# A change to a kernel

A Trainium2 kernel in Tile. Each change is traced through the code before it is run; then its result is given, and at the end why.

## The inputs

From the reference program:

~~~python
D_MODEL = 1024
BATCH = 1
SEQ = 1024
DEPTH = 1
DEC_BATCH = 8
DEC_SEQ = 4
PAST_LEN = 8192
PAGE_SIZE = 128
MLSTM_WIDTH = D_MODEL // 2
MLSTM_HEADS = 4
MLSTM_DH = MLSTM_WIDTH // MLSTM_HEADS
MLSTM_CHUNK = 64
SGU_WIDTH = D_MODEL // 4
SGU_HEADS = 4
SGU_DH = SGU_WIDTH // SGU_HEADS
SGU_CHUNK = 128
POOL_WIDTH = D_MODEL - MLSTM_WIDTH - SGU_WIDTH
POOL_WINDOWS = (2, 4, 8, 16)
POOL_GROUPS = len(POOL_WINDOWS)
POOL_DG = POOL_WIDTH // POOL_GROUPS
POOL_BUF = max(POOL_WINDOWS) - 1
PEER_HEADS = 8
PEER_NKEYS = 128
PEER_EXPERTS = PEER_NKEYS ** 2
PEER_TOPK = 16
PEER_DQ = 256
PEER_DK = PEER_DQ // 2
PEER_BLOCK = 128
ALPHA = (2 * DEPTH) ** 0.25
BETA = (8 * DEPTH) ** -0.25
LN_EPS = 1e-5
IN_COLS = 4 * MLSTM_WIDTH + 2 * MLSTM_HEADS + 2 * SGU_WIDTH + POOL_WIDTH
IN_SPLITS = [int(s) for s in np.cumsum([MLSTM_WIDTH] * 4 + [2 * MLSTM_HEADS] + [SGU_WIDTH] * 2 + [POOL_WIDTH])[:-1]]
kernel_name = 'hymba_mlstm_sgu_pool_peer_deepnorm_step'
~~~

The reference program's inputs, by name, type and shape:

~~~text
x_prompt: float32 [1, 1024, 1024]
x_sample: float32 [8, 4, 1024]
state_mlstm_C: float32 [1, 8, 4, 128, 128]
state_mlstm_n: float32 [1, 8, 4, 128]
state_mlstm_m: float32 [1, 8, 4]
state_pool: float32 [1, 8, 15, 256]
c_prompt: float32 [1, 1024]
c_sample: float32 [8, 1024]
w_ada: float32 [1, 1024, 6144]
b_ada: float32 [1, 6144]
w_in: float32 [1, 1024, 2824]
b_gate: float32 [1, 8]
mh_g: float32 [1, 512]
sgu_g: float32 [1, 256]
sgu_b: float32 [1, 256]
w_s: float32 [1, 4, 128, 128]
b_s: float32 [1, 4, 128]
w_pool: float32 [1, 4, 64, 64]
pool_scale: float32 [1, 256]
w_o: float32 [1, 1024, 1024]
ln1_g: float32 [1, 1024]
ln1_b: float32 [1, 1024]
w_pq: float32 [1, 1024, 2048]
peer_keys: float32 [1, 8, 2, 128, 128]
peer_u: float32 [1, 16384, 1024]
peer_v: float32 [1, 16384, 1024]
ln2_g: float32 [1, 1024]
ln2_b: float32 [1, 1024]
~~~

## The kernel

This version passes the check below. Parts that the changes do not touch are left out, as marked.

~~~python
from contextlib import ExitStack
import concourse.bass as bass
import concourse.tile as tile
from concourse import mybir
from concourse._compat import with_exitstack
F32 = mybir.dt.float32
F16 = mybir.dt.float16
BF16 = mybir.dt.bfloat16
I32 = mybir.dt.int32
U32 = mybir.dt.uint32
U16 = mybir.dt.uint16
AF = mybir.ActivationFunctionType
ALU = mybir.AluOpType
AX = mybir.AxisListType
P = 128
D = 1024
KD = D // P
NT = 8
NS = 32
NB = 8
H = 4
DH = 128
EPS = 1e-5
ALPHA = 2.0 ** 0.25
FAR = 1.0e4
LOW = -3.0e38
BUFS = {"ws": 5, "x": 2, "s": 6, "h": 8, "w": 3, "t": 4, D: 1, D // 2: 2}
LAG = 4
AHEAD = {"g_mixed": 1000, "g_routed": 1000, "g_even": 1000, "g_odd": 1000}
SPLIT = 1
LATE = 0
HOLD = {}
AHEAD_S, AHEAD_U, AHEAD_V, AHEAD_F = 2000, 2000, 2000, 4000
NORM, NORM4, KWA, MHA = 0, 0, 0, 0
PHASES = (
    (None, {"g_main": 1.0, "g_even": 0.7, "g_odd": 0.7, "g_mixed": 0.5, "g_routed": 0.5, "g_gather": 0.7}),
    (("routed", 0), {"g_main": 1.0, "g_even": 0.6, "g_odd": 0.6, "g_mixed": 0.6, "g_routed": 0.6, "g_gather": 0.5}),
    ("build", {"g_gates": 0.7, "g_even": 0.5, "g_odd": 0.5, "g_mixed": 0.5, "g_routed": 0.5, "g_gather": 0.7}),
    ("late", {"g_gather": 0.8}),
)
NROW = 5
MB = 2.78
GATHERED = (0, 1, 6, 7, NT)
DENSE = (2, 3, 4, 5)
PASSES = [0, 1], [2, 3, 4, 5, 6, 7, 8]
FRONT = [0, 1], [2, 3], [4, 5], [6]
BACK = [7, NT],
ND = len(DENSE) * P
TB = 32
BB = 16
NL = 6
PRE = [4 * g + 3 for g in range(32)]
GROUP = 4
SW, SU, SV, SG_, SC = 2.0 ** 8, 2.0 ** 8, 2.0 ** 6, 2.0 ** 12, 0.25
CANDS = [(j, 16 // (j + 1)) for j in range(16)]
NCAND = sum(n for _, n in CANDS)
def _cand_blocks():
    blocks, o, j = [], 0, 0
    while j < 16:
        w = 16 // (j + 1)
        n = 1
        while j + n < 16 and 16 // (j + n + 1) == w:
            n += 1
        blocks.append((j, n, w, o))
        o += n * w
        j += n
    return blocks
@with_exitstack
def kernel_body(ctx: ExitStack, tc: tile.TileContext, A, O):
    nc = tc.nc
    mm, tr = nc.tensor.matmul, nc.tensor.transpose
    V, S = nc.vector, nc.scalar
    small = ctx.enter_context(tc.tile_pool(name="small", bufs=1))
    dram = ctx.enter_context(tc.tile_pool(name="dram", bufs=1, space=bass.MemoryType.DRAM))
    psum = ctx.enter_context(tc.tile_pool(name="psum", bufs=1, space=bass.MemoryType.PSUM))
    class Scope:
        def __init__(self, name, side=None):
            self.cm = tc.tile_pool(name=name, bufs=1, side=side)
            self.pool = self.cm.__enter__()
        def close(self):
            self.cm.__exit__(None, None, None)
        def tile(self, name, shape, dtype=F32, bufs=1, tag=None):
            return self.pool.tile(list(shape), dtype, name=name, tag=tag or name, bufs=bufs)
    cur = {"front": Scope("front"), "proj": Scope("proj"), "rows": Scope("rows", "right")}
    def fin(name, n=D):
        if "fin" in cur:
            return cur["fin"].tile(name, (P, n), F32, BUFS[n], f"fin{n}")
        return xslab(name, (P, n)) if n == D else stream(name, (P, n))
    def run(*parts):
# ... lines 90 to 92 left out
        late = False
        while parts:
            if "late" in ready and not late:
                late = True
                now = max(busy)
                for x in parts:
                    x[0] = now if x[2].__name__ == "g_gather" else now + LATE
            p = min(x for x in parts if x[3] is None or x[3] in ready)
            if p[3] is not None:
                p[0], p[3] = max(p[0], now), None
            now = p[0]
            ahead = AHEAD.get(p[2].__name__, 0)
            tc.cur_priority -= ahead
            c = next(p[2], "end")
            tc.cur_priority += ahead
            if c == "end":
                parts.remove(p)
            elif c[0] == "wait":
                p[3] = c[1]
            else:
                end = now
                for e in range(3):
                    if c[e]:
                        busy[e] = max(busy[e], now) + c[e]
                        end = max(end, busy[e])
                p[0] += (end - now) * next(w for k, w in reversed(PHASES) if k is None or k in ready).get(p[2].__name__, 1.0)
    def xslab(name, shape=(P, D), dtype=F32):
        return cur["front"].tile(name, shape, dtype, BUFS["x"], "x")
    def slab(name, shape=(P, D), dtype=F32):
        return cur["front"].tile(name, shape, dtype, BUFS["s"], "s")
    def stream(name, shape=(P, D)):
        return cur["front"].tile(name, shape, F32, BUFS["ws"], "ws")
    def half(name, shape=(P, 528), dtype=F32):
        return cur["front"].tile(name, shape, dtype, BUFS["h"], "h")
    W = {}
    def bank(name, shape=(P, 512)):
        return psum.tile(list(shape), F32, name=name, tag="f", bufs=5)
    def keep(name, shape, dtype=F32, bufs=1):
        return small.tile(list(shape), dtype, name=name, tag=name, bufs=bufs)
    def work(name, shape, dtype=F32, bufs=1):
        return cur["front"].tile(name, shape, dtype, bufs)
    def load(name, src, dtype=F32, alloc=None):
        t = (alloc or work)(name, src.shape, dtype)
        nc.sync.dma_start(t, src)
        return t
    ada_d = dram.tile([9, 6 * D], F32, name="ada_d")
    ycat_d = dram.tile([NT + 1, P, KD, P], F32, name="ycat_d")
    G_d = dram.tile([ND // TB, P, P, TB], F32, name="G_d")
    qkvo_d = dram.tile([NT + 1, P, 4, 512], F32, name="qkvo_d")
    sd_d = dram.tile([max(len(PRE), 1), P, ND], F32, name="sd_d")
    xd_d = dram.tile([len(DENSE), P, 2, KD, P], F16, name="xd_d")
    x1_d = dram.tile([NT + 1, P, D], F32, name="x1_d")
    x2_d = dram.tile([NT + 1, P, D], F32, name="x2_d")
# ... lines 146 to 151 left out
    V.tensor_scalar(ce, ce, 1.0, None, op0=ALU.add)
# ... lines 153 to 155 left out
    GB = keep("GB", [P, 2, KD])
    held = {}
    def g_ada(bi):
        cols = [c0 + e for c0 in ((0, 1024), (3072, 2048), (4096, 5120))[bi] for e in (0, 512)]
        ps = bank("ps_ada")
        ab = held[bi] = stream("adab", (P, 512))
        for q in range(4):
            nc.sync.dma_start(ab[32 * q:32 * q + 32, :], A["b_ada"][0:1, cols[q]:cols[q] + 512].to_broadcast([32, 512]))
        if bi == 2:
            gb = stream("ln1", (P, 2, 512))
            for e, nm in enumerate(("ln1_g", "ln1_b")):
                for q in range(2):
                    nc.sync.dma_start(gb[32 * q:32 * q + 32, e, :], A[nm][0:1, q * 512:q * 512 + 512].to_broadcast([32, 512]))
        for k in range(KD):
            w = []
            for j in range(2):
                s = slab("wada")
                nc.sync.dma_start(s, A["w_ada"][k * P:(k + 1) * P, cols[2 * j]:cols[2 * j] + 1024])
                w.append(s)
            for q in range(4):
                mm(ps[32 * q:32 * q + 32, :], lhsT=cT[:, k, :], rhs=w[q // 2][:, (q % 2) * 512:(q % 2) * 512 + 512],
                   start=(k == 0), stop=(k == KD - 1), skip_group_check=True)
            yield 1.2, 0, 1.05 * MB
        V.tensor_add(ab, ps, ab)
        def by_channel(b):
            pt = bank("ps_adaT", (P, 4, P))
            for j in range(4):
                tr(pt[:, j, :], b[:, j * P:(j + 1) * P], ident)
            return pt
        if bi == 0:
            V.tensor_scalar(ab[64:128, :], ab[64:128, :], 1.0, None, op0=ALU.add)
            S.activation(adaT, by_channel(ab).rearrange("p j (q c) -> p j q c", q=4)[:, :, :, 0:9], AF.Copy)
        elif bi == 2:
            sc, sh = ab[0:64, :], held[1][0:64, :]
            V.tensor_scalar(sc, sc, 1.0, None, op0=ALU.add)
            V.tensor_mul(gb[0:64, 1, :], gb[0:64, 1, :], sc)
            V.tensor_add(sh, sh, gb[0:64, 1, :])
            V.tensor_mul(sc, sc, gb[0:64, 0, :])
            for e, b in enumerate((ab, held[1])):
                pt = by_channel(b)
                for q in range(2):
                    V.tensor_copy(GB[:, e, 4 * q:4 * q + 4], pt[:, :, 32 * q])
                for q in range(4):
                    c0 = (2 - e) * 2048 + q * 512
                    nc.sync.dma_start(ada_d[0:9, c0:c0 + 512], b[32 * q:32 * q + 9, :])
            held.clear()
        ready.add(("ada", bi))
        yield 0.6, 0.6, 0
    def load_block(c0, w=512, split=True):
        kk = 2048 // w
        r = [[], []] if split else [[]]
        for i in range(0, KD, kk):
            if not split:
                u = cur["proj"].tile("w", (P, kk, w), F32, BUFS["w"])
                nc.sync.dma_start(u, A["w_in"][i * P:(i + kk) * P, c0:c0 + w].rearrange("(k p) c -> p k c", p=P))
                r[0] += [u[:, k, :] for k in range(kk)]
                continue
            u = cur["proj"].tile("w", (P, 2, kk, w), F16, BUFS["w"])
            for j in range(0, kk, kk // 2):
                f = slab("wf", (P, kk // 2, w))
                k0 = (i + j) * P
                nc.sync.dma_start(f, A["w_in"][k0:k0 + kk // 2 * P, c0:c0 + w].rearrange("(k p) c -> p k c", p=P))
                h = u[:, 0, j:j + kk // 2, :]
                S.activation(h, f, AF.Copy, scale=SW)
                V.scalar_tensor_tensor(out=u[:, 1, j:j + kk // 2, :], in0=f, scalar=SW, in1=h, op0=ALU.mult, op1=ALU.subtract)
            for e in range(2):
                r[e] += [u[:, e, k, :] for k in range(kk)]
        return r
    def product(out, t, w, cs=None):
        n = NS if t == NT else P
        ps = ((0, 0),) if len(w) == 1 else ((0, 0), (0, 1), (1, 0))
        for i, (a, b) in enumerate(ps):
            for k in range(KD):
                x = X_[t][a][:, k, :n]
                y = w[b][k] if cs is None else w[b][k][:, cs]
                mm(out, lhsT=x if cs is None else y, rhs=y if cs is None else x, start=(i + k == 0),
                   stop=(i == len(ps) - 1 and k == KD - 1))
    C = {}
    def load_consts():
        W["g"] = load("w_g", A["w_g"])
        for nm in ("bgT", "cmask", "cmask_s", "id4", "mhgT", "mneg_s", "keep_s", "bmask_s"):
            C[nm] = load(nm, A[nm])
        ones = C["ones"] = work("ones4", [4, P])
        V.memset(ones, 1.0)
        o1 = C["ones1"] = work("ones1", [P, 1])
        V.memset(o1, 1.0)
        V.memset(Cst, 0.0)
    def load_mix_consts():
        mt = cur["proj"].tile
        C["band"] = load("band", A["band0"], alloc=mt)
        for nm in ("bandp", "band_s", "bandb_s", "psT", "wpool", "wsT", "wsT_s"):
            C[nm] = load(nm, A[nm], alloc=mt)
        for nm in ("sgu_g", "sgu_b"):
            C[nm] = mt(nm, [P, 256])
            nc.sync.dma_start(C[nm], A[nm].to_broadcast([P, 256]))
        for nm, n in (("wsT", P), ("wsT_s", NS)):
            nc.gpsimd.affine_select(out=C[nm], in_=C[nm], pattern=[[0, 4], [1, n]], compare_op=ALU.is_ge, fill=0.0,
                                    base=0, channel_multiplier=-1)
        for nm, n in (("bs", P), ("bs_s", NS)):
            b = C[nm] = mt(nm, [P, 2, n])
            for e in range(2):
                for c in range(2):
                    nc.sync.dma_start(b[64 * e:64 * e + 64, c, :], A[nm][2 * c + e:2 * c + e + 1, :].to_broadcast([64, n]))
# ... lines 259 to 261 left out
    Y_ = {}
    top = {}
    ready = set()
    X_ = {}
    def modulated(t):
        n = NS if t == NT else P
        X = xslab("X", (P, KD, n))
# ... lines 269 to 285 left out
        if SPLIT or t not in PASSES[0]:
            d = cur["proj"].tile(f"X{t if t > 1 else 6 + t}", (P, 2, KD, n), F16)
            X_[t] = [d[:, 0], d[:, 1]]
            S.activation(d[:, 0], X, AF.Copy)
            V.tensor_sub(d[:, 1], X, d[:, 0])
    def rstd_of(mv, n, g, eps=EPS):
        v = mv[:n, :, 1]
        ve = keep("ve", [P, 4], bufs=2)[:n, :g]
        y = keep("vy", [P, 4], bufs=2)[:n, :g]
        y2 = keep("vy2", [P, 4], bufs=2)[:n, :g]
        V.tensor_scalar(ve, v, eps, None, op0=ALU.add)
        V.tensor_scalar(y.bitcast(I32), ve.bitcast(I32), 1, None, op0=ALU.arith_shift_right)
        V.tensor_scalar(y.bitcast(I32), y.bitcast(I32), -1.0, float(0x5F3759DF), op0=ALU.mult, op1=ALU.add)
        for i in range(3):
            V.tensor_mul(y2, y, y)
            V.tensor_mul(y2, y2, ve)
            V.tensor_scalar(y2, y2, -0.5, 1.5, op0=ALU.mult, op1=ALU.add)
            V.tensor_mul(v if i == 2 else y, y, y2)
    def heads(a):
        return a.rearrange("p (h c) -> p h c", h=H)
    def g_proj(t, j, w):
        n = NS if t == NT else P
        f = 1.0 / SW if SPLIT or t not in PASSES[0] else 1.0
        d = half("QKVO"[j]) if t == 0 else cur["proj"].tile("out", (P, 512), F32, 2)
        b = bank("pj")
# ... lines 311 to 332 left out
        else:
            nc.sync.dma_start(qkvo_d[t, :n, j, :], d[:n])
        if j >= 2:
            ready.add((("proj", "gate")[j - 2], t))
        yield 5.2 if SPLIT or t not in PASSES[0] else 6.9, 0, 0.25 * MB
    gates = work("gates", [P, NT + 1, 8])
    def g_rec(t):
        if t > 0:
            yield from wait(("state", t - 1))
        yield from wait(("proj", t))
        smp = t == NT
        n = NS if smp else P
        nb = NB if smp else 1
        L = n // nb
        if t == 0:
            qT, kT, VT = (held.pop((j, "qkvo")) for j in range(3))
            VT = heads(VT)
        else:
            qT, kT, VT = half("Q"), half("K"), half("VT", (P, H, 132))
# ... lines 352 to 361 left out
        R = work("rows", [4, 6, P], bufs=1)
        ri, lf, rb, ra, rm, t0 = (R[:, i, :n] for i in range(6))
        RT = work("rowsT", [4, 4, P], bufs=1)
# ... lines 365 to 368 left out
        S.activation(t0, t0, AF.Ln, bias=1.0)
        V.scalar_tensor_tensor(out=lf, in0=lf, scalar=0.0, in1=t0, op0=ALU.min, op1=ALU.subtract)
        yield 1.8, 0.3, 0.5 * MB
        kb = C["keep_s"] if smp else C["ones"]
        V.tensor_tensor_scan(out=rb, data0=kb[:, :n], data1=lf, initial=0.0, op0=ALU.mult, op1=ALU.add)
        V.tensor_sub(RT[:, 0, :n], ri, rb)
        seg = lambda a: a.rearrange("p (b i) -> p b i", b=nb)
        if t in m_prev:
            mp = m_prev[t]
# ... lines 378 to 392 left out
        S.activation(RT[:, 3, :n], t0, AF.Exp, scale=-1.0)
        V.tensor_tensor(out=seg(RT[:, 2, :n]), in0=mpb, in1=seg(rm), op=ALU.subtract)
        S.activation(RT[:, 2, :n], RT[:, 2, :n], AF.Exp)
        V.tensor_tensor(out=seg(RT[:, 1, :n]), in0=seg(RT[:, 0, :n]), in1=mend.to_broadcast([4, nb, L]), op=ALU.subtract)
        S.activation(RT[:, 1, :n], RT[:, 1, :n], AF.Exp)
        dec = work("dec", [4, nb] if smp else [4, 1], bufs=1) if not smp else work("dec_s", [4, nb])
        V.tensor_tensor(out=dec.unsqueeze(2), in0=mp.unsqueeze(2), in1=mend, op=ALU.subtract)
        S.activation(dec, dec, AF.Exp)
        mn = work("m_s" if smp else "m", [4, nb], bufs=2)
        V.tensor_tensor(out=mn.unsqueeze(2), in0=seg(rb)[:, :, L - 1:L], in1=mend, op=ALU.add)
        m_prev[t + 1] = mn
        dg = work("dg_s" if smp else "dg", [4, 4, nb], bufs=1)
        V.tensor_tensor(out=dg, in0=dec.unsqueeze(1).to_broadcast([4, 4, nb]),
                        in1=C["id4"].unsqueeze(2).to_broadcast([4, 4, nb]), op=ALU.mult)
# ... lines 407 to 415 left out
        TT = work("TT", [P, 4, 4], bufs=2)
# ... lines 417 to 420 left out
        WP = half("WP", (P, H, P))
        mk = C["cmask_s"] if smp else C["cmask"]
        for h in range(H):
            V.scalar_tensor_tensor(out=WP[:n, h, :n], in0=pM[:n, h, :n], scalar=TT[:n, 0, h:h + 1], in1=mk[:n, :n],
                                   op0=ALU.subtract, op1=ALU.max)
        S.activation(WP[:n, :, :n], WP[:n, :, :n], AF.Exp, scale=-1.0)
        yield 1.2, 3.2, 0
# ... lines 428 to 435 left out
        KW = half("KW", (P, 512))
# ... lines 437 to 443 left out
        HN = half("HN", (P, H, 132))
# ... lines 445 to 479 left out
        ready.add(("state", t))
        yield from wait(("gate", t))
        if t > 0:
            SG = half("SG")
            nc.sync.dma_start(SG[:n, 0:512], qkvo_d[t, :n, 3, :])
        else:
            SG = held.pop((3, "qkvo"))
        SG = SG[:n, 0:512]
        dn = work("dn", [P, 4], bufs=1)
        V.scalar_tensor_tensor(out=dn[:n], in0=HN[:n, :, 128], scalar=-1.0, in1=TT[:n, 3, :], op0=ALU.mult, op1=ALU.max)
        V.tensor_tensor(out=dn[:n], in0=dn[:n], in1=HN[:n, :, 128], op=ALU.max)
# ... lines 491 to 493 left out
        mv = keep("mv", [P, 4, 2], bufs=2)
# ... lines 495 to 503 left out
        V.tensor_tensor(out=HN[:n, :, 0:128], in0=HN[:n, :, 0:128], in1=SG.rearrange("p (h d) -> p h d", h=H), op=ALU.mult)
        yield 0, 3.8, 0
        Y = y_tile(t, 0)
# ... lines 507 to 516 left out
    def y_tile(t, h):
        if t == 0:
            if t not in Y_:
                Y_[t] = slab("Y", (P, KD, P))
            return Y_[t][:, 4 * h:4 * h + 4, :]
        return half("YA", (P, 4, P)) if h == 0 else heads(cur["proj"].tile("out", (P, 512), F32, 2))
    def y_done(t, h, Y):
        n = NS if t == NT else P
        if t > 0:
            nc.sync.dma_start(ycat_d[t, :, 4 * h:4 * h + 4, :n], Y[:, :, :n])
        ready.add(("y", t, h))
    def g_mixers(t, wvp, wu):
# ... lines 529 to 531 left out
        mt = cur["proj"].tile
# ... lines 533 to 536 left out
        yield 5.2 if SPLIT or t not in PASSES[0] else 6.9, 0, 0
        VN = mt("VN", [P, 4, 64])
        pv4 = pvp[:n, 0:256].rearrange("p (g d) -> p g d", g=4)
        st = keep("st", [P, 4, 6], bufs=2)
        mv = keep("mv", [P, 4, 2], bufs=2)
# ... lines 542 to 556 left out
        US = mt("US", [P, 2, P])
# ... lines 558 to 582 left out
        PL = mt("PL", [P, 2, P])
        S.activation(PL[:, :, :n], pp[:, :, :n], AF.Copy)
        yield 1.0, 0, 0
        Y = y_tile(t, 1)
        pb = bank("pb", (P, 2, P))
        ws = C["wsT_s"] if smp else C["wsT"]
# ... lines 589 to 594 left out
        py = bank("py", (P, 2, P))
# ... lines 596 to 599 left out
        V.tensor_tensor(out=Y[:, 2:4, :n], in0=py[:, :, :n], in1=C["psT"].unsqueeze(2).to_broadcast([P, 2, n]), op=ALU.mult)
        y_done(t, 1, Y)
        yield 0.9, 0.4, 0
    def g_state_s(qT, KW, VT, TT, HN, dg):
# ... lines 604 to 612 left out
        for h in range(H):
            CT = xslab("CT_s", (P, NB, P))
# ... lines 615 to 634 left out
        V.tensor_tensor(out=nq.rearrange("p h (b i) -> p h b i", b=NB),
                        in0=qT[:, :, :n].rearrange("p h (b i) -> p h b i", b=NB),
                        in1=nT.unsqueeze(3).to_broadcast([P, H, NB, 4]), op=ALU.mult)
# ... lines 638 to 653 left out
    def bc_row(name, col, t, alloc=slab, n=D):
        s = alloc(name)
        if t < NT:
            nc.sync.dma_start(s[:, 0:n], ada_d[0:1, col:col + n].to_broadcast([P, n]))
        else:
            for i in range(4):
                nc.sync.dma_start(s[i:NS:4, 0:n], ada_d[1:9, col:col + n])
        return s
    def par_row(name, c):
        s = fin(name, c.stop - c.start)
        nc.sync.dma_start(s, A[name][:, c].to_broadcast([P, c.stop - c.start]))
        return s
# ... lines 666 to 671 left out
    X2 = {}
    def normalize(out, x, mv):
        if NORM and "fin2" not in ready:
            V.scalar_tensor_tensor(out=mv[:, 0:1], in0=mv[:, 0:1], scalar=-1.0, in1=mv[:, 1:2], op0=ALU.mult, op1=ALU.mult)
            S.activation(out, x, AF.Identity, scale=mv[:, 1:2], bias=mv[:, 0:1])
        else:
            V.tensor_scalar(out, x, mv[:, 0:1], mv[:, 1:2], op0=ALU.subtract, op1=ALU.mult)
    def normalize4(out, x, mv):
        if NORM4:
            V.scalar_tensor_tensor(out=mv[:, :, 0], in0=mv[:, :, 0], scalar=-1.0, in1=mv[:, :, 1], op0=ALU.mult, op1=ALU.mult)
        for h in range(H):
            if NORM4:
                S.activation(out[:, h], x[:, h], AF.Identity, scale=mv[:, h, 1:2], bias=mv[:, h, 0:1])
            else:
                V.tensor_scalar(out[:, h], x[:, h], mv[:, h, 0:1], mv[:, h, 1:2], op0=ALU.subtract, op1=ALU.mult)
    def ln_rows(z, n):
        st = keep("st", [P, 4, 6], bufs=2)
        mv = keep("mv", [P, 4, 2], bufs=2)
        for e in range(2):
            V.bn_stats(st[:n, e, :], z[:n, e * 512:e * 512 + 512])
        V.bn_aggr(mv[:n, 0, :], st[:n, 0:2, :])
        rstd_of(mv[:, 0:1, :], n, 1)
        normalize(z[:n], z[:n], mv[:n, 0])
    def g_mix(ts):
        ns = {t: NS if t == NT else P for t in ts}
        py, z = {}, {}
        for t in ts:
            for h in range(2):
                yield from wait(("y", t, h))
            if t > 0:
                Y_[t] = slab("Y", (P, KD, P))
                nc.sync.dma_start(Y_[t][:, :, :ns[t]], ycat_d[t, :, :, :ns[t]])
# ... lines 704 to 720 left out
        for t in ts:
# ... lines 722 to 725 left out
            V.scalar_tensor_tensor(out=z[t][:n], in0=x[:n], scalar=ALPHA, in1=z[t][:n], op0=ALU.mult, op1=ALU.add)
            ln_rows(z[t], n)
            nc.sync.dma_start(x1_d[t, :n, :], z[t][:n])
            yield 0, 3.0, 1.0 * MB
            if t < NT:
# ... lines 731 to 737 left out
                yield 1.8, 0, 0
            if t in DENSE:
                yield from g_x_split(DENSE.index(t), t)
            elif t < NT:
                x2 = slab("x2")
# ... lines 743 to 764 left out
    def g_route(ts, early=False):
# ... lines 766 to 769 left out
        for h in range(8):
# ... lines 771 to 773 left out
            for p in range(2):
# ... lines 775 to 782 left out
                for i, t in enumerate(ts):
                    if i and ns[t] == P:
                        continue
                    j = i + 1
                    while j < m and ns[ts[j]] == ns[t]:
                        j += 1
                    S.activation(qc[:, i:j, :ns[t]], pq[:, i:j, :ns[t]], AF.Copy)
# ... lines 790 to 809 left out
    def g_choice(ts, early=False):
        for t in ts:
# ... lines 812 to 815 left out
            G = top[t][2][:, 1]
# ... lines 817 to 823 left out
    def g_select(t, n, h0, nh):
        TV, TI, rt = top[t]
        a0, a1 = 2 * h0, 2 * (h0 + nh)
        CA = work("CA", [P, 4, NCAND])[:n]
# ... lines 828 to 837 left out
        TF = work("TF", [P, 8, 16], F16)[:n]
        DI = work("DI", [P, 8, 16], F16)[:n]
        V.tensor_copy(TF, TI[:n, a0:a1])
        V.tensor_copy(DI[:, :, 0:1], TF[:, :, 0:1])
        V.tensor_tensor(out=DI[:, :, 1:16], in0=TF[:, :, 1:16], in1=TF[:, :, 0:15], op=ALU.subtract)
        PR = slab("PR", (P, 8, 16, 16), F16)[:n]
        S.activation(PR, DI.unsqueeze(3).to_broadcast([n, 8, 16, 16]), AF.Copy)
        yield 0, 1.7, 0
        PV = work("PV", [P, 4, 16])[:n]
        PI = work("PI", [P, 4, 16], U32)[:n]
# ... lines 848 to 855 left out
        IF, G = rt[:n, 0, h0:h0 + nh], rt[:n, 1, h0:h0 + nh]
        V.tensor_tensor(out=G, in0=PV, in1=PV[:, :, 0:1].to_broadcast([n, nh, 16]), op=ALU.subtract)
        PF = work("PF", [P, 2, 4, 16], F16)[:n]
        WK = slab("WK", (P, 2, 4, 16, 16), F16)[:n]
        GE, OF = WK[:, 0], WK[:, 1]
        steps = lambda e: rank[:n, e].unsqueeze(1).to_broadcast([n, nh, 16, 16])
        over = lambda a: a.unsqueeze(2).to_broadcast([n, nh, 16, 16])
        def total(X):
            for k in (8, 4, 2, 1):
                V.tensor_add(X[:, :, 0:k, :], X[:, :, 0:k, :], X[:, :, k:2 * k, :])
        V.tensor_copy(PF[:, 0], PI)
        V.tensor_tensor(out=GE, in0=over(PF[:, 0]), in1=steps(0), op=ALU.is_ge)
        V.tensor_tensor(out=OF, in0=GE, in1=steps(1), op=ALU.mult)
        V.tensor_tensor(out=PR[:, 0:8:2], in0=PR[:, 0:8:2], in1=GE, op=ALU.mult)
        total(OF)
        yield 0, 2.8, 0
        V.tensor_tensor(out=PF[:, 1], in0=PF[:, 0], in1=OF[:, :, 0, :], op=ALU.subtract)
        V.tensor_tensor(out=GE, in0=over(PF[:, 1]), in1=steps(2), op=ALU.is_ge)
        V.tensor_tensor(out=PR[:, 1:8:2], in0=PR[:, 1:8:2], in1=GE, op=ALU.mult)
        total(PR)
        V.scalar_tensor_tensor(out=IF, in0=PR[:, 0:8:2, 0, :], scalar=float(P), in1=PR[:, 1:8:2, 0, :], op0=ALU.mult,
                               op1=ALU.add)
# ... lines 878 to 881 left out
    def g_scale():
        t = bc_row("bound", SC2, 0)
        u = bc_row("bound2", SH2, 0)
        S.activation(t, t, AF.Abs, scale=32.0)
        S.activation(u, u, AF.Abs)
        V.tensor_add(t, t, u)
        V.tensor_reduce(out=scale[:, 0:1], in_=t, axis=AX.X, op=ALU.max)
        e = scale[:, 0:1].bitcast(I32)
        V.tensor_scalar(e, e, 0x7F800000, None, op0=ALU.bitwise_and)
        b = scale[:, 0:1]
        V.tensor_scalar(scale[:, 1:2], b, 2.0 ** -14 / SU, None, op0=ALU.mult)
        V.tensor_scalar(scale[:, 3:4], b, 2.0 ** -14 / (SC * SV), None, op0=ALU.mult)
        V.reciprocal(scale[:, 0:1], b)
        V.tensor_scalar(scale[:, 0:1], scale[:, 0:1], 2.0 ** 14, None, op0=ALU.mult)
        V.tensor_scalar(scale[:, 2:3], scale[:, 0:1], SC / SG_, None, op0=ALU.mult)
        yield 0, 5, 2 * MB
    def g_x_split(i, t):
        x2T = X2[t]
        d = slab("xs", (P, 2, KD, P), F16)
        S.activation(d[:, 0], x2T, AF.Copy, scale=scale[:, 0:1])
        V.scalar_tensor_tensor(out=d[:, 1], in0=x2T, scalar=scale[:, 0:1], in1=d[:, 0], op0=ALU.mult, op1=ALU.subtract)
        nc.sync.dma_start(xd_d[i], d)
        ready.add(("split", t))
        yield 0, 1.2, 0.5 * MB
    def g_weights(i, t):
        sc = cur["build"]
        if "rep" not in C:
            C["rep"] = sc.tile("rep", [P, P, BB], F16)
            V.tensor_copy(C["rep"], iota16.unsqueeze(2).to_broadcast([P, P, BB]))
        IF, G = (top[t][2][:, e].rearrange("p h j -> p (h j)") for e in range(2))
        pt = bank("ptg", (P, 2, P))
        tr(pt[:, 0, :], IF, ident)
        tr(pt[:, 1, :], G, ident)
        ix = sc.tile("ix", [P, 2, P], I32)
        V.tensor_copy(ix[:, 0, :], pt[:, 0, :])
        V.tensor_scalar(ix[:, 1, :], ix[:, 0, :], P - 1, None, op0=ALU.bitwise_and)
        V.tensor_scalar(ix[:, 0, :], ix[:, 0, :], 7, None, op0=ALU.arith_shift_right)
        fx = sc.tile("fx", [P, 4, P], F16, 2)
        fl = sc.tile("fl", [P, P], F32, 2)
        V.tensor_copy(fx[:, 0:2, :], ix)
        V.tensor_scalar(fx[:, 2, :], pt[:, 1, :], SG_, None, op0=ALU.mult)
        V.scalar_tensor_tensor(out=fx[:, 3, :], in0=pt[:, 1, :], scalar=SG_, in1=fx[:, 2, :], op0=ALU.mult,
                               op1=ALU.subtract)
        V.tensor_copy(fl, fx[:, 3, :])
        yield 0.4, 1.0, 0
        for b in range(P // BB):
            ab = sc.tile("ab", [P, 3, P, BB], F16, 2)
            f = [fx[:, j, b * BB:b * BB + BB].unsqueeze(1).to_broadcast([P, P, BB]) for j in range(4)]
            eq = ab[:, 2]
            V.tensor_tensor(out=ab[:, 0], in0=C["rep"], in1=f[0], op=ALU.is_equal)
            V.tensor_tensor(out=eq, in0=C["rep"], in1=f[1], op=ALU.is_equal)
            V.tensor_tensor(out=ab[:, 1], in0=eq, in1=f[2], op=ALU.mult)
            V.tensor_tensor(out=eq[:, :, NL:], in0=eq[:, :, NL:], in1=f[3][:, :, NL:], op=ALU.mult)
            for j in range(NL):
                S.activation(eq[:, :, j], eq[:, :, j], AF.Copy, scale=fl[:, b * BB + j:b * BB + j + 1])
            if b * BB % TB == 0:
                gs = [sc.tile("gs", [P, 64, TB], F32, 2) for _ in range(2)]
            for t4 in range(0, BB, 4):
                pg = bank("pgm", (P, 4, P))
                for j in range(4):
                    for e in range(2):
                        mm(pg[:, j, :], lhsT=ab[:, 0, :, t4 + j], rhs=ab[:, 1 + e, :, t4 + j], start=(e == 0), stop=(e == 1))
                t0 = b * BB % TB + t4
                for e in range(2):
                    S.activation(gs[e][:, :, t0:t0 + 4].rearrange("p c t -> p t c"), pg[:, :, 64 * e:64 * e + 64], AF.Copy)
                yield 0.6, 1.1, 0.4 * MB
            if (b + 1) * BB % TB == 0:
                for e in range(2):
                    nc.sync.dma_start(G_d[i * (P // TB) + b * BB // TB, :, 64 * e:64 * e + 64, :], gs[e])
    def scores(ps, us, xd):
        m = 0
        for a, b in ((0, 0), (0, 1), (1, 0)):
            for k in range(KD):
                mm(ps, lhsT=us[a][:, k, :], rhs=xd[:, :, b, k, :], start=(m == 0), stop=(m == 23))
                m += 1
    def g_pre():
        yield from wait("build")
        for t in DENSE:
            yield from wait(("split", t))
        cur["xd"] = Scope("xd", "right")
        xd = cur["xd"].tile("xd", [P, len(DENSE), 2, KD, P], F16)
        C["xd"] = xd
        for i in range(len(DENSE)):
            nc.sync.dma_start(xd[:, i], xd_d[i])
        for i, n in enumerate(PRE):
# ... lines 967 to 969 left out
            S.activation(us[0], u, AF.Copy, scale=SU)
            V.scalar_tensor_tensor(out=us[1], in0=u, scalar=SU, in1=us[0], op0=ALU.mult, op1=ALU.subtract)
            ps = bank("psd", (P, len(DENSE), P))
            scores(ps, us, xd)
            o = half("so", (P, ND))
# ... lines 975 to 978 left out
    def g_dense(sc):
        nch = P
        npair = GROUP // 2
        U, US, GL, PS, COEF, VR, VS, ACC, PO = ({} for _ in range(9))
        xd = C["xd"]
        for i in range(len(DENSE)):
            ACC[i] = sc.tile(f"acc{i}", [P, D])
        def ld_g(q):
            if q < nch // 4:
                w = GL[q] = sc.tile("g8", [P, ND // TB, 4, TB], F32, 2)
                nc.sync.dma_start(w, G_d[:, :, 4 * q:4 * q + 4, :].rearrange("b p c t -> p b c t"))
        todo = [n for n in range(nch) if n not in PRE]
        def ld_u(i):
            if i < len(todo):
                n = todo[i]
                U[n] = sc.tile("u", [P, KD, P], F32, 2)
                nc.sync.dma_start(U[n], A["peer_uT"][n])
        def sp_u(i):
            if i < len(todo):
                n = todo[i]
                u = U.pop(n)
                us = US[n] = sc.tile("us", [P, 2, KD, P], F16, 2)
                S.activation(us[:, 0], u, AF.Copy, scale=SU)
                V.scalar_tensor_tensor(out=us[:, 1], in0=u, scalar=SU, in1=us[:, 0], op0=ALU.mult, op1=ALU.subtract)
        pv3 = A["peer_v"].rearrange("(a b) d -> a b d", b=P)
        def ld_v(x):
            if x < 2 * npair * (nch // GROUP):
                g, e, q = x // (2 * npair), x // npair % 2, x % npair
                VR[x] = sc.tile("v", [P, 2, 512], F32, 2)
                c0 = g * GROUP + 2 * q
                nc.sync.dma_start(VR[x], pv3[:, c0:c0 + 2, e * 512:e * 512 + 512])
        def sp_v(x):
            if x in VR:
                v = VR.pop(x)
                vs = VS[x] = sc.tile("vs", [P, 2, 2, 512], F16, 2 * npair)
                S.activation(vs[:, 0], v, AF.Copy, scale=SV)
                V.scalar_tensor_tensor(out=vs[:, 1], in0=v, scalar=SV, in1=vs[:, 0], op0=ALU.mult, op1=ALU.subtract)
        def ld_s(n):
            if n in PRE:
                PS[n] = sc.tile("act", [P, ND], F32, 3)
                nc.sync.dma_start(PS[n], sd_d[PRE.index(n)])
        def mm_s(n):
            us = US.pop(n)
            PS[n] = bank("psd", (P, len(DENSE), P))
            scores(PS[n], (us[:, 0], us[:, 1]), xd)
        def coef(n):
# ... lines 1025 to 1027 left out
            else:
                ps = ps.rearrange("p i t -> p (i t)")
                t = sc.tile("act", [P, ND], F32, 3)
# ... lines 1031 to 1034 left out
            if n % 2 == 0:
                COEF[n // 2] = sc.tile("coef", [P, 2, 2, ND], F16, 2 * npair)
# ... lines 1037 to 1039 left out
        def out(g, e, i):
            po = PO[g, e, i] = bank("po")
            m = 0
            for c in range(GROUP):
                d = COEF[(g * GROUP + c) // 2][:, c % 2]
                vs = VS[(2 * g + e) * npair + c // 2]
                for a, b in ((0, 0), (0, 1), (1, 0)):
                    mm(po, lhsT=d[:, a, i * P:(i + 1) * P], rhs=vs[:, b, c % 2, :], start=(m == 0), stop=(m == 3 * GROUP - 1))
                    m += 1
        def acc(g, e, i):
            po = PO.pop((g, e, i))
            a = ACC[i][:, e * 512:e * 512 + 512]
            if g == 0:
                V.tensor_scalar(a, po, scale[:, 3:4], None, op0=ALU.mult)
            else:
                V.scalar_tensor_tensor(out=a, in0=po, scalar=scale[:, 3:4], in1=a, op0=ALU.mult, op1=ALU.add)
        def ready_end():
            for i, t in enumerate(DENSE):
                E[i] = cur["fin"].tile(f"e{i}", (P, D))
                nc.sync.dma_start(E[i], x1_d[t])
                yield
            for i in range(len(DENSE)):
                alpha_x1(E[i], P)
                yield
        def end(i):
            z = ACC[i]
            V.tensor_mul(z, z, R["g2"])
            V.tensor_add(z, z, E[i])
            ln_rows(z, P)
            V.tensor_mul(z, z, R["ln2_g"])
            V.tensor_add(z, z, R["ln2_b"])
            nc.sync.dma_start(O["y_p"][DENSE[i] * P:(DENSE[i] + 1) * P, :], z)
        E = {}
        more = ready_end()
        ng = nch // GROUP
        ops = [("s", n) for n in range(GROUP)]
        for g in range(ng - 1):
            for e in range(2):
                for i in range(len(DENSE)):
                    ops.append(("o", g, e, i))
                    if i % 2:
# ... lines 1081 to 1090 left out
        for j, op in enumerate(ops):
            if last:
                (coef if last[0] == "s" else acc)(*last[1:])
                if last[:3] == ("o", ng - 1, 1):
                    end(last[3])
            if op[0] == "s":
                n = op[1]
# ... lines 1098 to 1111 left out
            if j > len(ops) - 60 and j % 3 == 0:
                next(more, None)
            last = op
            if op[0] == "o":
# ... lines 1116 to 1120 left out
        acc(*last[1:])
        end(last[3])
        yield 0, 5, 0
    fold = load("fold", A["fold"], alloc=keep)
# ... lines 1125 to 1133 left out
    def gather(table, idx):
        s = cur["rows"].tile("row", (P, D), F32, NROW)
        nc.gpsimd.indirect_dma_start(out=s[:], out_offset=None, in_=A[table],
                                     in_offset=bass.IndirectOffsetOnAxis(ap=idx, axis=0))
        return s
    def u_items(t):
        smp = t == NT
        n = NS if smp else P
        IF, G = (top[t][2][:, e].rearrange("p h j -> p (h j)") for e in range(2))
        x2 = cur["rows"].tile("x2u", [P, D])
# ... lines 1144 to 1153 left out
        def step(k):
            if not smp and k % 16 == 0:
                V.tensor_copy(ii[:, k:k + 16], IF[:, k:k + 16])
            s = gather("peer_u", ii[:, k:k + 1])
            def use():
                V.scalar_tensor_tensor(out=s, in0=s, scalar=1.0, in1=x2, op0=ALU.mult, op1=ALU.mult,
                                       accum_out=sv[:, k:k + 1])
            return use
        for k in range(NS if smp else P):
            yield lambda k=k: step(k)
        def finish():
            if smp:
# ... lines 1166 to 1173 left out
            pt = psum.tile([P, 2, P], F32, name="ptc", tag="g", bufs=1)
# ... lines 1175 to 1182 left out
    def v_items(t):
        smp = t == NT
        cT_, iT = coef[t]
        pv = [psum.tile([P, 512], F32, name=f"acc{e}", tag=f"acc{e}", bufs=1) for e in range(2)]
        nj = 8 if smp else 32
        hold = {}
        for j in range(nj):
            for q in range(4):
                def step(j=j, q=q):
                    if j % 2 == 0 and q == 0:
                        ce_ = hold["c"] = cur["rows"].tile("cexp", [P, 2, 4, 32], F32, 2)
# ... lines 1194 to 1203 left out
                    def use():
                        for e in range(2):
                            mm(pv[e][32 * q:32 * q + 32, :], lhsT=l, rhs=s[:, e * 512:e * 512 + 512], start=(j == 0),
                               stop=(j == nj - 1), skip_group_check=True)
                    return use
                yield step
        def finish():
            src = pv
            if smp:
                src = []
                f = cur["rows"].tile("row", (P, D), F32, NROW)
# ... lines 1215 to 1228 left out
    R = {}
    def load_rows():
        for nm in ("g2", "ln1_g", "ln1_b", "ln2_g", "ln2_b"):
            R[nm] = cur["fin"].tile("r_" + nm, (P, D))
            nc.sync.dma_start(R[nm], (ada_d[0:1, G2:G2 + D] if nm == "g2" else A[nm]).to_broadcast([P, D]))
    def alpha_x1(x, n):
        V.scalar_tensor_tensor(out=x[:n], in0=x[:n], scalar=ALPHA, in1=R["ln1_g"][:n], op0=ALU.mult, op1=ALU.mult)
        V.scalar_tensor_tensor(out=x[:n], in0=R["ln1_b"][:n], scalar=ALPHA, in1=x[:n], op0=ALU.mult, op1=ALU.add)
    ahead = {}
    def g_ahead(t):
        n = NS if t == NT else P
        x = cur["fin"].tile("x1f", (P, D))
        nc.sync.dma_start(x[:n], x1_d[t, :n, :])
        ahead[t] = x, bc_row("g2s", G2, t, lambda nm: cur["fin"].tile(nm, (P, D))) if t == NT else R["g2"]
        yield
        yield
        alpha_x1(x, n)
        yield
    def g_finish(t, n, src):
        x, g2 = ahead.pop(t)
        z = cur["rows"].tile("z", (P, D))
        for e in range(2):
            c = slice(e * 512, e * 512 + 512)
            V.tensor_mul(z[:n, c], src[e][:n], g2[:n, c])
        yield 0, 1.2, 0
        V.tensor_add(z[:n], z[:n], x[:n])
        yield 0, 1.2, 0
        ln_rows(z, n)
        yield 0, 3, 0
        V.tensor_mul(z[:n], z[:n], R["ln2_g"][:n])
        yield 0, 1.2, 0
        V.tensor_add(z[:n], z[:n], R["ln2_b"][:n])
        nc.sync.dma_start(O["y_s"] if t == NT else O["y_p"][t * P:(t + 1) * P, :], z[:n])
        yield 0, 1.2, 1.5
    def finish_tile(t, n, src):
        z = cur["rows"].tile("z", (P, D))
        for e in range(2):
            S.activation(z[:n, e * 512:e * 512 + 512], src[e][:n], AF.Copy)
        for e in range(2):
            c = slice(e * 512, e * 512 + 512)
            r = bc_row("g2", G2 + e * 512, t, lambda nm: fin(nm, 512), 512)
            V.tensor_mul(z[:n, c], z[:n, c], r[:n, 0:512])
            x1 = fin("x1f", 512)
            nc.sync.dma_start(x1[:n], x1_d[t, :n, c])
            r = par_row("ln1_g", c)
            V.scalar_tensor_tensor(out=x1[:n], in0=x1[:n], scalar=ALPHA, in1=r[:n], op0=ALU.mult, op1=ALU.mult)
            V.tensor_add(z[:n, c], z[:n, c], x1[:n])
            r = par_row("ln1_b", c)
            V.scalar_tensor_tensor(out=z[:n, c], in0=r[:n], scalar=ALPHA, in1=z[:n, c], op0=ALU.mult, op1=ALU.add)
        ln_rows(z, n)
        for e in range(2):
            c = slice(e * 512, e * 512 + 512)
            r = par_row("ln2_g", c)
            V.tensor_mul(z[:n, c], z[:n, c], r[:n])
            r = par_row("ln2_b", c)
            V.tensor_add(z[:n, c], z[:n, c], r[:n])
        nc.sync.dma_start(O["y_s"] if t == NT else O["y_p"][t * P:(t + 1) * P, :], z[:n])
    def g_main():
        load_consts()
        load_mix_consts()
        yield from g_ada(0)
        for ts in PASSES:
            yield from g_first(ts)
        cur["proj"].close()
        cur["build"] = Scope("build")
        ready.add("build")
        for t in DENSE:
            yield from wait(("weights", t))
        yield from wait("chosen")
        yield from wait("pre")
        for t in (NT - 1, NT):
            yield from wait(("y", t, 0))
        flush(0)
        cur["build"].close()
        cur["front"].close()
        cur["dense"] = Scope("dense")
        cur["fin"] = Scope("fin")
        cur["front"] = Scope("late")
        ready.add("late")
        BUFS["ws"] = 2
        BUFS["s"] = 5
        BUFS["t"] = 2
        dense = g_dense(cur["dense"])
        while "last" not in ready:
            yield next(dense)
        flush(0)
        cur["front"].close()
        cur["fin"].close()
        cur["fin"] = Scope("fin2")
        load_rows()
        yield from dense
    def g_first(ts):
        split = SPLIT or ts is not PASSES[0]
        w = load_block(0, split=split)
        for j in range(4):
            wn = load_block(j * 512 + 512 if j < 3 else 2312, split=split)
            yield 0, 4.5 if split else 0, 2 * MB
            for t in ts:
                if j == 0:
                    modulated(t)
                    yield 0.5, 1.1, 0.5 * MB
                yield from g_proj(t, j, w)
            w = wn
        wu = load_block(2056, 256, split)
        yield 0, 0, MB
        for t in ts:
            yield from g_mixers(t, w, wu)
    def g_even():
        for t in range(0, NT + 1, 2):
            yield from g_rec(t)
    def g_odd():
        for t in range(1, NT, 2):
            yield from g_rec(t)
    def g_gates():
        yield from wait("build")
        for i, t in enumerate(DENSE):
            yield from wait(("routed", t))
            yield from g_weights(i, t)
            ready.add(("weights", t))
    def g_cond():
        yield from wait(("ada", 0))
        yield from g_ada(1)
        yield from g_ada(2)
        yield from g_scale()
    def g_mixed():
        yield from wait(("ada", 2))
        before = None
        for ts in FRONT:
            if before:
                yield from wait(("routing", before[0]))
            yield from g_mix(ts)
            ready.add(("mixed", ts[0]))
            before = ts
        yield from wait("late")
        for ts in BACK:
            yield from g_mix(ts)
            ready.add(("mixed", ts[0]))
            yield from wait(("routed", ts[-1]))
    def g_routed():
        for ts in FRONT + BACK:
            yield from wait(("mixed", ts[0]))
            ready.add(("routing", ts[0]))
            yield from g_route(ts, early=(ts[0] == 0))
    def g_chosen():
        for ts in list(FRONT) + list(BACK):
            yield from wait(("scored", ts[0]))
            yield from g_choice(ts, early=(ts[0] == 0))
            if ts == FRONT[-1]:
                ready.add("chosen")
        ready.add("last")
    pend = []
    def sooner(ahead, f):
        tc.cur_priority -= ahead
        r = f()
        tc.cur_priority += ahead
        return r
    def flush(n):
        while len(pend) > n:
            sooner(*pend.pop(0))
    def g_gather():
        todo = list(GATHERED)
        t = us = vs = None
        nu = nv = iu = iv = 0
        soon = iter(())
        done = []
        while todo or us or vs or done:
            if us is None and todo and (todo[0], 0) in ready and len(done) < 2:
                t = todo.pop(0)
                us, iu = list(u_items(t)), 0
                nu = len(us) - 1
            if vs is None and done:
                vs, iv = list(v_items(done[0])), 0
                nv = len(vs) - 1
            need = None
            if us:
                need = ("routed", t) if iu == nu else (t, 7 if t == NT else iu // 16)
            if us and need in ready and (not vs or iu * nv <= 1.4 * (iv - HOLD.get(t, 0) * nv) * nu):
                if iu == nu:
                    flush(0)
                    sooner(AHEAD_F, us[-1])
                    us = None
                    done.append(t)
                    continue
                pend.append((AHEAD_U, sooner(AHEAD_S, us[iu])))
                iu += 1
                c = 0, 1.14, 1.46
            elif vs:
                if iv == nv:
                    flush(0)
                    yield from vs[-1]()
                    vs = None
                    done.pop(0)
                    continue
                if R and iv >= nv - 24 and iv % 4 == 0:
                    if iv == nv - 24:
                        soon = g_ahead(done[0])
                    next(soon, None)
                pend.append((AHEAD_V, sooner(AHEAD_S, vs[iv])))
                iv += 1
                c = 0.43, 0, 1.46
            else:
                yield from wait(need or (todo[0], 0))
                continue
            flush(LAG)
            yield c
    run(g_main(), g_even(), g_odd(), g_gates(), g_pre(), g_cond(), g_mixed(), g_routed(), g_chosen(), g_gather())
    for nm in ("fin", "dense", "xd", "rows"):
        cur[nm].close()
def wait(key):
    yield "wait", key
_OUTS = {
    "y_p": (1024, 1024), "y_s": (32, 1024), "C_p": (128, 4, 129), "m_p": (4, 1), "pool_p": (15, 256),
# ... lines 1441 to 1443 left out
def _arrays(np, i):
    f = lambda a: np.ascontiguousarray(a, dtype=np.float32)
    a = {}
    x, xs = np.asarray(i["x_prompt"])[0], np.asarray(i["x_sample"]).reshape(NS, D)
# ... lines 1448 to 1459 left out
    a["peer_u"], a["peer_v"] = f(i["peer_u"][0]), f(i["peer_v"][0])
    for nm in ("ln1_g", "ln1_b", "ln2_g", "ln2_b", "sgu_g", "sgu_b"):
        a[nm] = f(i[nm])
    a["bgT"] = f(np.asarray(i["b_gate"]).reshape(2, 4).T)
# ... lines 1464 to 1466 left out
    ws = np.asarray(i["w_s"][0])
# ... lines 1468 to 1473 left out
    a["bs"], a["bs_s"] = f(bs), f(np.tile(bs[:, :4], (1, NB)))
# ... lines 1475 to 1483 left out
    same = (s4 // 4) == (t4 // 4)
# ... lines 1485 to 1502 left out
    a["mneg_s"] = f(np.tile(np.where(first, LOW, 0.0), (4, 1)))
    a["keep_s"] = f(np.tile(np.where(first, 0.0, 1.0), (4, 1)))
# ... lines 1505 to 1510 left out
def kernel(**inputs):
# ... lines 1512 to 1516 left out
    A = {k: nc.dram_tensor(f"in_{k}", v.shape, F32, kind="ExternalInput").ap() for k, v in arrays.items()}
    O = {k: nc.dram_tensor(f"out_{k}", s, F32, kind="ExternalOutput").ap() for k, s in _OUTS.items()}
# ... lines 1519 to 1533 left out
~~~

## The check

Each version is built for the chip and then run in the instruction-level simulator with its race detector on. The run must end, and the outputs must be finite and agree with the reference within bounds. A version can fail by a data race, a semaphore race, a deadlock, NaN or inf, wrong values, a read of memory that it has not written, or a refusal by the build. The simulator fills memory that was never written with NaN and refuses most reads of bytes that still belong to an earlier tile. Tile gives a tile its slot at its first write; tiles of one tag take their slots in the order in which the code first writes them, while other ready work may be reordered; a deadlock over slots is found when the kernel is built.

## Change 1, to the kernel above

~~~diff
--- before.py
+++ after.py
@@ -28,23 +28,25 @@
 LAG = 4
 AHEAD = {"g_mixed": 1000, "g_routed": 1000, "g_even": 1000, "g_odd": 1000}
 SPLIT = 1
+COND = "ada", 0
+EARLY = "proj", "gate"
 LATE = 0
 HOLD = {}
 AHEAD_S, AHEAD_U, AHEAD_V, AHEAD_F = 2000, 2000, 2000, 4000
 NORM, NORM4, KWA, MHA = 0, 0, 0, 0
 PHASES = (
-    (None, {"g_main": 1.0, "g_even": 0.7, "g_odd": 0.7, "g_mixed": 0.5, "g_routed": 0.5, "g_gather": 0.7}),
+    (None, {"g_main": 0.96, "g_even": 0.72, "g_odd": 0.72, "g_mixed": 0.5, "g_routed": 0.5, "g_gather": 0.66}),
     (("routed", 0), {"g_main": 1.0, "g_even": 0.6, "g_odd": 0.6, "g_mixed": 0.6, "g_routed": 0.6, "g_gather": 0.5}),
     ("build", {"g_gates": 0.7, "g_even": 0.5, "g_odd": 0.5, "g_mixed": 0.5, "g_routed": 0.5, "g_gather": 0.7}),
     ("late", {"g_gather": 0.8}),
 )
 NROW = 5
 MB = 2.78
-GATHERED = (0, 1, 6, 7, NT)
-DENSE = (2, 3, 4, 5)
-PASSES = [0, 1], [2, 3, 4, 5, 6, 7, 8]
-FRONT = [0, 1], [2, 3], [4, 5], [6]
-BACK = [7, NT],
+GATHERED = (0,1,6,7,NT)
+DENSE = (2,3,4,5)
+PASSES = [0],[1,2,3,4,5,6,7,8]
+FRONT = [0],[1,2],[3],[4,5],[6]
+BACK = [7,NT],
 ND = len(DENSE) * P
 TB = 32
 BB = 16
@@ -339,7 +341,7 @@
     def g_rec(t):
         if t > 0:
             yield from wait(("state", t - 1))
-        yield from wait(("proj", t))
+        yield from wait((EARLY[t > 1], t))
         smp = t == NT
         n = NS if smp else P
         nb = NB if smp else 1
@@ -684,14 +686,18 @@
                 S.activation(out[:, h], x[:, h], AF.Identity, scale=mv[:, h, 1:2], bias=mv[:, h, 0:1])
             else:
                 V.tensor_scalar(out[:, h], x[:, h], mv[:, h, 0:1], mv[:, h, 1:2], op0=ALU.subtract, op1=ALU.mult)
-    def ln_rows(z, n):
+    def ln_rows(z, n, gb=None):
         st = keep("st", [P, 4, 6], bufs=2)
         mv = keep("mv", [P, 4, 2], bufs=2)
         for e in range(2):
             V.bn_stats(st[:n, e, :], z[:n, e * 512:e * 512 + 512])
         V.bn_aggr(mv[:n, 0, :], st[:n, 0:2, :])
         rstd_of(mv[:, 0:1, :], n, 1)
-        normalize(z[:n], z[:n], mv[:n, 0])
+        if gb:
+            V.scalar_tensor_tensor(out=z[:n], in0=z[:n], scalar=mv[:n, 0, 0:1], in1=gb[0][:n], op0=ALU.subtract, op1=ALU.mult)
+            V.scalar_tensor_tensor(out=z[:n], in0=z[:n], scalar=mv[:n, 0, 1:2], in1=gb[1][:n], op0=ALU.mult, op1=ALU.add)
+        else:
+            normalize(z[:n], z[:n], mv[:n, 0])
     def g_mix(ts):
         ns = {t: NS if t == NT else P for t in ts}
         py, z = {}, {}
@@ -1065,9 +1071,7 @@
             z = ACC[i]
             V.tensor_mul(z, z, R["g2"])
             V.tensor_add(z, z, E[i])
-            ln_rows(z, P)
-            V.tensor_mul(z, z, R["ln2_g"])
-            V.tensor_add(z, z, R["ln2_b"])
+            ln_rows(z, P, (R["ln2_g"], R["ln2_b"]))
             nc.sync.dma_start(O["y_p"][DENSE[i] * P:(DENSE[i] + 1) * P, :], z)
         E = {}
         more = ready_end()
@@ -1246,18 +1250,15 @@
         yield
     def g_finish(t, n, src):
         x, g2 = ahead.pop(t)
-        z = cur["rows"].tile("z", (P, D))
+        z = cur["rows"].tile("row", (P, D), F32, NROW) if t == NT else cur["rows"].tile("z", (P, D))
         for e in range(2):
             c = slice(e * 512, e * 512 + 512)
             V.tensor_mul(z[:n, c], src[e][:n], g2[:n, c])
         yield 0, 1.2, 0
         V.tensor_add(z[:n], z[:n], x[:n])
         yield 0, 1.2, 0
-        ln_rows(z, n)
-        yield 0, 3, 0
-        V.tensor_mul(z[:n], z[:n], R["ln2_g"][:n])
-        yield 0, 1.2, 0
-        V.tensor_add(z[:n], z[:n], R["ln2_b"][:n])
+        ln_rows(z, n, (R["ln2_g"], R["ln2_b"]))
+        yield 0, 4.2, 0
         nc.sync.dma_start(O["y_s"] if t == NT else O["y_p"][t * P:(t + 1) * P, :], z[:n])
         yield 0, 1.2, 1.5
     def finish_tile(t, n, src):
@@ -1284,9 +1285,8 @@
             V.tensor_add(z[:n, c], z[:n, c], r[:n])
         nc.sync.dma_start(O["y_s"] if t == NT else O["y_p"][t * P:(t + 1) * P, :], z[:n])
     def g_main():
+        yield from g_ada(0)
         load_consts()
-        load_mix_consts()
-        yield from g_ada(0)
         for ts in PASSES:
             yield from g_first(ts)
         cur["proj"].close()
@@ -1320,6 +1320,8 @@
     def g_first(ts):
         split = SPLIT or ts is not PASSES[0]
         w = load_block(0, split=split)
+        if ts is PASSES[0]:
+            load_mix_consts()
         for j in range(4):
             wn = load_block(j * 512 + 512 if j < 3 else 2312, split=split)
             yield 0, 4.5 if split else 0, 2 * MB
@@ -1346,7 +1348,7 @@
             yield from g_weights(i, t)
             ready.add(("weights", t))
     def g_cond():
-        yield from wait(("ada", 0))
+        yield from wait(COND)
         yield from g_ada(1)
         yield from g_ada(2)
         yield from g_scale()
@@ -1415,7 +1417,9 @@
             elif vs:
                 if iv == nv:
                     flush(0)
-                    yield from vs[-1]()
+                    end = vs[-1]()
+                    while (x := sooner(AHEAD_F, lambda: next(end, None))):
+                        yield x
                     vs = None
                     done.pop(0)
                     continue
~~~

### Trace

1. The diff in order.
 - Constants: `COND` and `EARLY` are new; `PHASES` weights change; `PASSES` becomes `[0],[1,...,8]`; `FRONT` becomes `[0],[1,2],[3],[4,5],[6]`.
 - `g_rec`: the wait on `("proj", t)` becomes `(EARLY[t > 1], t)`.
 - `ln_rows`: optional `gb`, two fused VectorE operations on `z`, `mv`, `gb`.
 - Dense `end` and `g_finish`: use `gb`; `z` for `t == NT` takes tag `row`.
 - `g_main`/`g_first`: `g_ada(0)` comes before `load_consts`; `load_mix_consts` moves after the first `load_block` of pass 0.
 - `g_cond`: waits on `COND`.
 - `g_gather`: the finishing generator is stepped through `sooner`.
 - `PASSES` also reaches the tags `X{...}` in pool `proj`, through `modulated`.

2. `COND` and `EARLY`. `COND` equals `("ada", 0)`, the old key. `EARLY[t > 1]` gives "proj" for t = 0, 1 and "gate" for t = 2..8. `g_proj` adds `("proj","gate")[j - 2]` for j = 2 and 3, so both keys are raised for every t. For t = 2..8 the later `wait(("gate", t))` then resolves at once. These waits exist only while the code is generated; they close.

3. `ln_rows` with `gb`. The first operation is (z − mean)·g, the second (that)·rstd + b, which equals the old normalise, multiply, add up to rounding. Does `mv` hold both numbers? `bn_aggr` writes `mv[:n, 0, :]`, and `rstd_of` overwrites element 1 in its last trip, before both reads. The scalars are `[n, 1]` fp32 columns, the rows come from `load_rows`, and all are SBUF operands. `R` is loaded before `yield from dense` resumes, where `end` runs. Tile orders the in-place dependent operations. Closed.

4. `z` with tag `row`. It is one more `[P, D]` F32 tile of the five-slot tag, with the same shape as `gather`'s. `flush(0)` issues the pending uses before the finish is run, so earlier row tiles have their readers in the program. No cycle is visible; part of `finish` is left out.

5. Moved loads. Does anything read a constant before it is loaded? `g_ada(0)` reads `cT`, `ident` and `adaT`, none set by `load_consts`. `g_rec(0)` waits for `("proj", 0)`, which follows `load_consts`. The mixer constants are read in `g_mixers`, after the j loop of `g_first`, and the new call precedes that loop. Closed as far as the printed lines go.

6. `FRONT`. `g_mix([1, 2])` waits for `y` of tiles 1 and 2, which now both come from pass 1. `g_routed` and `g_chosen` walk the same lists and key by `ts[0]`; `FRONT[-1]` is still `[6]`. `BACK` is unchanged in content. No missing key appears.

7. `PASSES` and the tag of the split input. The line is `d = cur["proj"].tile(f"X{t if t > 1 else 6 + t}", (P, 2, KD, n), F16)`. `Scope.tile` uses `bufs=1` and `tag or name`, so each name is one slot. `SPLIT` is 1, so the line runs for every t.
 - Pass 0, t = 0: tag X6.
 - Pass 1, t = 1: tag X7.
 - Pass 1, t = 2..5: X2..X5.
 - Pass 1, t = 6: X6, after pass 0 has issued all uses of tile 0.
 - Pass 1, t = 7: X7, the slot of t = 1.
 - Pass 1, t = 8: X8.
 In the earlier split, tiles 0 and 1 were both finished in pass 0 before 6 and 7 were made. Now 1 and 7 share a pass.

8. Is tile 1's X7 still needed when tile 7's is first written? `g_first` runs j on the outside and t on the inside, and calls `modulated(t)` only for j = 0. Code order in pass 1:
 - j = 0: modulated(1), proj(1,0), ..., modulated(7), proj(7,0), modulated(8), proj(8,0).
 - j = 1: proj(1,1), ..., proj(8,1); then j = 2 and 3.
 - afterwards `g_mixers(1)`, ..., `g_mixers(8)`.
 `product` reads `X_[t][a][:, k, :n]`. The callers' lines in `g_proj` and `g_mixers` are partly left out, but the `w` handed to them and the `out` of `product` leave no other source for the projection. So `X_[1]` has readers at j = 1, 2, 3 and perhaps in the mixers, all behind `modulated(7)` in code.

9. Can the scheduler let those readers run first? The first write of tile 7's X7 is `S.activation(d[:, 0], X, AF.Copy)`. It needs the slot, which is released only after every accessor of tile 1's X7, proj(1,1) included. proj(1,1) writes `bank("pj")`, tag `f`, five slots. Tiles of one tag are first written in code order, so that bank comes after the bank of proj(7,0). The first write of the latter is a matmul that reads tile 7's X7. The cycle is: X7(7) waits for proj(1,1); proj(1,1)'s bank waits for proj(7,0)'s bank; proj(7,0) waits for X7(7). More bank slots would not cut it, since the order of first writes binds.

10. Might it appear as stale data instead? `X_[1]` and `X_[7]` are distinct tile objects, and Tile releases a tile only after all its accessors, so no overwrite happens early. What remains is the slot cycle, found when the kernel is built. It does not depend on timing.

11. `g_gather`: `while (x := sooner(AHEAD_F, lambda: next(end, None)))` ends on None; `g_finish` yields non-empty tuples, which are truthy. Closed.

12. Weighing. Steps 2 to 6 and 11 close. Steps 7 to 10 give a fault on every schedule: tag X7 with one slot holds tiles 1 and 7 within one pass. The forecast is a deadlock over slots at build time. The remaining doubt is the unprinted part of `modulated` and the callers of `product`.

Verdict before the run: it deadlocks (chance of passing: 4 in 100).

### Result

The version deadlocked.

~~~text
DeadlockException: Deadlock detected!
Tile w_1051 (needed by I-1054, InstActivation from kernel.py::221) is waiting for a slot of tag 'w' (without tag= or offset=, a tile's tag is its name) of pool 'proj' (bufs=3); all of that tag's slots are held by w_1024, w_1033, w_1042.
Tile X7_2213 (needed by I-2214, InstActivation from kernel.py::291) is waiting for a slot of tag 'X7' (without tag= or offset=, a tile's tag is its name) of pool 'proj' (bufs=1); all of that tag's slots are held by X7_1088.
Tile CT_s_7105 (needed by I-7106, InstDMACopy from kernel.py::617) is waiting for a slot of tag 'x' of pool 'front' (bufs=2); all of that tag's slots are held by X_2193, X_2407.
Tile wf_2639 (needed by I-2640, InstDMACopy from kernel.py::219) is waiting for a slot of tag 's' of pool 'front' (bufs=6); all of that tag's slots are held by wf_1052, wf_1056, wf_2626, wf_2630, wf_2635, x2T_1547.
Tile wpq_2648 (needed by I-2649, InstDMACopy from kernel.py::783) is waiting for a slot of tag 'ws' of pool 'front' (bufs=5); all of that tag's slots are held by wpq_2370, wpq_2388, wpq_2458, wpq_2577, wpq_2611.
Tile keys_2608 (needed by I-2609, InstDMACopy from kernel.py::778) is waiting for a slot of tag 'keys' (without tag= or offset=, a tile's tag is its name) of pool 'front' (bufs=2); all of that tag's slots are held by keys_2367, keys_2455.
If the tiles on a line above must be live at the same time, raise bufs= for their tag or give some of them another tag.
  line 1523, in kernel: with tile.TileContext(nc, schedule_with_timeline_sim=True) as tc:
~~~

## Trying a fix

Steps 7 to 9 found this fault: `X7_2213`, tile 7's split input, waits for the only slot, held by `X7_1088`, tile 1's. The waiting `w_1051` likely belongs to pass 1's second block and closes the same circle: proj(1,1) reads it, while proj(7,0) must free a slot of `w`. The new `PASSES` line sets it off. A repair has to give tile 1 a slot that no tile of pass 1 uses; tile 0 may keep sharing X6.

~~~diff
--- before.py
+++ after.py
@@ -287,5 +287,5 @@
         X_[t] = [X]
         if SPLIT or t not in PASSES[0]:
-            d = cur["proj"].tile(f"X{t if t > 1 else 6 + t}", (P, 2, KD, n), F16)
+            d = cur["proj"].tile(f"X{t or 6}", (P, 2, KD, n), F16)
             X_[t] = [d[:, 0], d[:, 1]]
             S.activation(d[:, 0], X, AF.Copy)
~~~

Tags X1 to X8 now belong to tiles 1 to 8, one each, and X6 also serves tile 0, whose readers all stand in pass 0. So proj(7,0) no longer depends on proj(1,1), and the block slots of `w` can turn over. The new tag costs 2 * 8 * 128 * 2 = 4096 bytes per partition in `proj`; the total cannot be summed from the printed lines. A build refusal for space, or a second slot cycle under the new `FRONT`, is the main doubt. Chance of passing: 73 in 100.

The patched version was refused by the build.

~~~text
ValueError: Not enough space for pool "rows" with 30 kb per partition, max_allocated=0 in MemoryType.SB. There was 26.25 kb per partition left
  Pool allocated at kernel.py:81
  line 1524, in kernel: kernel_body(tc, A, O)
~~~

### A second try, on top of the first

The build now stops at the placing of pool `rows`, which says nothing about slots. The first patch fell short by its extra 4 KiB: `rows` asks for 30 kb where 26.25 kb is left. The printed tags give that sum: `row` 5 * 4, `x2u` 4, `z` 4, `cexp` 2 * 1. Tag `z` keeps 4 kb for one tile per finish, and the change moved only tile NT's to `row`; one printed `z` in `finish_tile` and the other arm in `g_finish` still demand the slot. A repair has to free at least 3.75 kb. Moving both to `row` leaves 20 + 4 + 2 = 26 kb. Lowering `NROW` would not do: `LAG` of 4 keeps four uses pending while a fifth row is gathered. Tile 1's own slot must stay.

~~~diff
--- before.py
+++ after.py
@@ -1251,5 +1251,5 @@
     def g_finish(t, n, src):
         x, g2 = ahead.pop(t)
-        z = cur["rows"].tile("row", (P, D), F32, NROW) if t == NT else cur["rows"].tile("z", (P, D))
+        z = cur["rows"].tile("row", (P, D), F32, NROW)
         for e in range(2):
             c = slice(e * 512, e * 512 + 512)
@@ -1263,5 +1263,5 @@
         yield 0, 1.2, 1.5
     def finish_tile(t, n, src):
-        z = cur["rows"].tile("z", (P, D))
+        z = cur["rows"].tile("row", (P, D), F32, NROW)
         for e in range(2):
             S.activation(z[:n, e * 512:e * 512 + 512], src[e][:n], AF.Copy)
~~~

The pool needs 26 kb against 26.25 kb, so it fits by 0.25 kb. `flush(0)` puts every pending row use ahead of the finish in code, and `g_gather` starts no gather until the finish ends, so `z` waits only for rows whose readers stand earlier. Pools placed beside `rows` in later phases gain 4 kb. The open risk is what the deadlock hid: slots under `FRONT` with groups `[0]` and `[1,2]`, and the left-out parts of `finish`. Chance of passing: 80 in 100.

The patched version passed the check.

The run confirms that tile 1's own slot ends the deadlock and that `rows` then fits; the patched version was not run on a chip. The patch cures the fault and keeps what the change set out to do; of the change's own lines it rewrites one, the choice of `z` in `g_finish`, so that every finish takes tag `row`. It gives up 4 KiB in `proj` and the separate `z` slot, so a finish now takes one of the five `row` slots. The two hunks were tested only together, and the callers of `g_finish` and `finish_tile` are left out.

The second try's ground against a lower `NROW` does not hold. A pending use depends on its own row and not on the fifth one, so with four slots the fifth gather could wait for the first use, although that use stands later in the code. The printed lines show no circle in this, and 16 + 4 + 4 + 2 = 26 kb would fit as well; it was not tried.

## Why change 1 failed

A single-slot tag can serve two tiles only if every use of the first can run before the first write of the second. A use that stands later in the code still can, unless it depends, by data, by the slots of another tag or otherwise, on a use of the second tile. `PASSES = [0, 1], [2, 3, 4, 5, 6, 7, 8]` gave that to `X7` before the change; `g_first`, with j outside and t inside, gives it to no two tiles of one pass. A 512-column block takes two of the three `w` slots, so the second block is complete only after every projection of the first, tile 7's included, and tile 1's next projection reads that second block.

The second rule is of space: every tag holds its slots while its pool is open, so an added `X` slot in `proj` has to be found elsewhere.

On a chip. The build stops while the instructions are being ordered, so no program exists and nothing reaches a chip.

The trace in hindsight. The forecast was right. Steps 7, 8 and 10 decided it, and they hold: one slot, two tiles in one pass, and a wait found at the build.

Step 5 lists `adaT` among what `g_ada(0)` reads, while the printed `S.activation(adaT, ...)` writes it. Step 9 closes the cycle through `bank("pj")`, tag `f`. The message lists no waiting `f` tile; it lists `w`, which the trace never examined, so the `f` link is unconfirmed.

The trace did not count space. Its fault asks for one more slot, and the first try showed that this slot did not fit until the `z` tag was given up.

The patched version keeps the changes of steps 2 to 6 and 11, and their closings stand for the check. In step 4 the `row` tag now also serves the other finishes.

To carry over. When a change regroups loop items into passes, list the tags computed from the item index and look for two items of one pass that share a single-slot tag while the earlier item still has readers after the later one's first write. For such a pair, follow what those readers wait for: if it leads, by data or by slots, to a use of the later item's tile, the build deadlocks. If the cure is another slot, count the space of every pool that is open beside it.
